# A change to a kernel

A Trainium2 kernel in raw Bass. Each change is traced through the code before it is run; then its result is given, and at the end why.

## The inputs

From the reference program:

~~~python
D_MODEL = 1024
BATCH = 1
SEQ = 1024
DEPTH = 2
DEC_BATCH = 8
DEC_SEQ = 4
PAST_LEN = 2048
PAGE_SIZE = 128
N_EVEN = (DEPTH + 1) // 2
N_ODD = DEPTH // 2
W_CONV = D_MODEL // 2
CONV_WIDTH = 31
N_HEADS = 8
HEAD_DIM = 64
KV_HEADS = 2
GROUP = N_HEADS // KV_HEADS
W_ATTN = N_HEADS * HEAD_DIM
KV_W = 2 * KV_HEADS * HEAD_DIM
CMP_STRIDE = 16
CMP_BLOCK = 2 * CMP_STRIDE
SEL_BLOCK = 64
N_SEL = 16
WINDOW = 512
Q_BLOCK = 128
W_POOL = D_MODEL
POOL_WINDOWS = (2, 4, 8, 16)
N_POOL_GROUPS = 4
POOL_GROUP_W = W_POOL // N_POOL_GROUPS
POOL_MAX = 16
LN_EPS = 1e-5
NEG_INF = -1e30
SEL_FORCE = 1e9
DEEPNORM_ALPHA = (2 * DEPTH) ** 0.25
DEEPNORM_BETA = (8 * DEPTH) ** -0.25
EVEN_SPLITS = (W_CONV, W_CONV, W_CONV, W_ATTN, KV_W, KV_W, KV_W, 3 * N_HEADS, W_ATTN)
E_IN = 3 * W_CONV + 2 * W_ATTN + 3 * KV_W + 3 * N_HEADS
kernel_name = 'hybrid_conv_nsa_pool_decoder_step'
~~~

The reference program's inputs, by name, type and shape:

~~~text
x_prompt: float32 [1, 1024, 1024]
x_sample: float32 [8, 4, 1024]
cache_kv_cmp: float32 [1, 160, 128, 2, 2, 64]
cache_kv_sel: float32 [1, 160, 128, 2, 2, 64]
state_win_kv: float32 [1, 8, 512, 2, 2, 64]
state_conv: float32 [1, 8, 30, 512]
state_pool: float32 [1, 8, 15, 1024]
page_table: int32 [8, 16]
w_in_even: float32 [1, 1024, 3352]
w_cmp: float32 [1, 32, 2, 2, 64]
conv_w: float32 [1, 31, 512]
conv_b: float32 [1, 512]
conv_ln_g: float32 [1, 512]
conv_ln_b: float32 [1, 512]
w_out_even: float32 [1, 1024, 1024]
w_in_odd: float32 [1, 1024, 2048]
w_pool_grp: float32 [1, 4, 256, 256]
pool_scale: float32 [1, 1024]
w_out_odd: float32 [1, 1024, 1024]
ln_g: float32 [2, 1024]
ln_b: float32 [2, 1024]
~~~

## The kernel

This version passes the check below. Parts that the changes do not touch are left out, as marked.

~~~python
from contextlib import ExitStack
import numpy as np
import concourse.bass as bass
from concourse import mybir
F32 = mybir.dt.float32
F32R = mybir.dt.float32r
BF16 = mybir.dt.bfloat16
I32 = mybir.dt.int32
ALU = mybir.AluOpType
ACT = mybir.ActivationFunctionType
AX = mybir.AxisListType.X
P = 128
D = 1024
SEQ = 1024
DB, DS = 8, 4
NSAMP = DB * DS
T = SEQ + NSAMP
CH = T // 3
KT = D // P
# ... lines 20 to 24 left out
PAST, PAGE = 2048, 128
# ... lines 26 to 30 left out
NBLK = PAST // SELB
NFREE = NBLK - 2
NPICK = 16 - 3
WIN = 512
# ... lines 35 to 43 left out
VW = PMAX - 1 + SEQ
VS = PMAX - 1 + DS
# ... lines 46 to 56 left out
def program(nc, x_prompt, x_sample, cache_kv_cmp, cache_kv_sel, state_win_kv, state_conv, state_pool, page_table,
# ... lines 58 to 61 left out
    with ctx:
# ... lines 63 to 72 left out
        PS = ctx.enter_context(nc.psum_tensor("PS", [P, 8, 512], F32))
# ... lines 74 to 76 left out
        Q = at("Q", [P, 4, T], F32, 67584)
# ... lines 78 to 113 left out
        STAT = const("STAT", [P, 48])
# ... lines 115 to 117 left out
        CWT = SM[:, 0:136].rearrange("p (i k) -> p i k", i=4)
# ... lines 119 to 151 left out
        TM = at("TM", [P, NTT, 768], F32, 164832)
        def values_copied(eng):
            eng.wait_ge(s_tma, 3)
            eng.wait_ge(s_tmv, 2)
# ... lines 156 to 184 left out
        def sp_program(sp):
# ... lines 186 to 219 left out
            for t in range(DS):
                sp.dma_start(gate_dram[:, :, t, :], GTOK[t:NSAMP:DS, 8, :].rearrange("p (g c) -> p g c", c=3)).then_inc(s_gd, 16)
            sp.wait_ge(s_gd, 16 * DS)
            for a in range(2):
                sp.dma_start(GR[:, a, :], gate_dram[4 * a:4 * a + 4].rearrange("b g t c -> (b g t) c")).then_inc(s_gr, 16)
# ... lines 225 to 241 left out
        def low(eng, m):
            n = width(m)
            eng.wait_ge(s_wh, m + 1)
            eng.tensor_tensor(WL[:, m % 2, :, 0:n], WRAW[:, m % 2, :, 0:n], WH[:, m % 2, :, 0:n].bitcast(F32),
                              ALU.subtract).then_inc(s_wl, 1)
        def pool_program(po):
            k = [0]
            def link(ins):
                k[0] += 1
                ins.then_inc(s_pool, 1)
                po.wait_ge(s_pool, k[0])
# ... lines 253 to 262 left out
            def gather(n):
# ... lines 264 to 291 left out
            for i in range(4):
                po.wait_ge(s_ys, i + 1)
                po.tensor_tensor(Y[:, i, :], Y[:, i, :], AG[i][:, :], ALU.mult).then_inc(s_ya, 1)
# ... lines 295 to 299 left out
        def act_program(act):
# ... lines 301 to 363 left out
            def deviation(c):
                act.wait_ge(s_sqr, 4 * c + 4)
                act.activation(RSTD[:, c, :], PS[:, LN_BANK[1][c], 0:CH], ACT.Sqrt, bias=EPSC[:, :]).then_inc(s_stdc, 1)
# ... lines 367 to 380 left out
            for m in range(NM + 1):
# ... lines 382 to 384 left out
                if m in (3, 4, 6, 8):
                    i = (3, 4, 6, 8).index(m)
                    act.wait_ge(s_u, i + 1)
                    act.activation(Y[:, i, 0:SEQ], U[:, i, 0:SEQ], ACT.Identity, bias=CWT[:, i, CW:CW + 1],
                                   scale=CWT[:, i, 0:1]).then_inc(s_tap0, 1)
# ... lines 390 to 395 left out
                elif m == 20:
                    act.wait_ge(s_ut, 1)
                    act.activation(UROW[0:CW - 1, 0, :], PS[0:CW - 1, 6, :], ACT.Copy).then_inc(s_ue, 1)
                    act.activation(UROW[:, 1, :], PS[0:NSAMP, 7, :], ACT.Copy).then_inc(s_ue, 1)
# ... lines 400 to 402 left out
                elif m == 23:
                    act.wait_ge(s_gt, 1)
                    act.activation(GTOK[:, 0:8, :], PS[:, 7, 0:192].rearrange("p (t g) -> p t g", g=24), ACT.Copy)
                    act.activation(GTOK[0:NSAMP, 8, :], PS[0:NSAMP, 7, 192:216], ACT.Copy).then_inc(s_gtok, 1)
# ... lines 407 to 425 left out
            act.activation(TM[0:NSAMP, 8, 384:768], PS[0:NSAMP, 7, 0:384], ACT.Copy).then_inc(s_tma, 1)
            act_late(act)
        def dve_program(v):
            k = [0]
            def link(ins):
                k[0] += 1
                ins.then_inc(s_dve, 1)
                v.wait_ge(s_dve, k[0])
# ... lines 434 to 479 left out
            def compress_prompt():
                v.wait_ge(s_ev, 2 + M_KV + 2)
                for x in range(2):
# ... lines 483 to 489 left out
                    v.tensor_tensor(KCT[:, x, 0:NCP], AB[:, 0:NCP], AB[:, 65:128], ALU.add).then_inc(s_kct, 1)
# ... lines 491 to 509 left out
            TAPS = [(pair, t, i) for pair in range(2) for t in range(1, CW) for i in (2 * pair, 2 * pair + 1)]
            done = [0]
            def taps(n):
                for c in range(done[0], min(done[0] + n, len(TAPS))):
                    pair, t, i = TAPS[c]
# ... lines 515 to 519 left out
                    v.scalar_tensor_tensor(dst, src, CWT[:, i, t:t + 1], dst, ALU.mult, ALU.add).then_inc(s_cv, 1)
# ... lines 521 to 550 left out
            for c in range(3):
# ... lines 552 to 554 left out
                for i in range(4):
                    v.tensor_tensor(Y[:, i, cols], Y[:, i, cols], RSTD[:, c, :], ALU.mult).then_inc(s_yn, 1)
# ... lines 557 to 560 left out
        def pe_program(pe):
# ... lines 562 to 703 left out
            for n in range(5):
                if n == 4:
                    pe.wait_ge(s_stdc, 3)
                    for j, x in enumerate((3, 4, 5)):
                        ins = pe.transpose(PS[0:NSAMP, 7, j * P:j * P + P], KV[:, x, SEQ:T], ident[:, :])
# ... lines 709 to 717 left out
        (s_sc, s_nm, s_exp, s_rc, s_scl, s_tpt, s_pted, s_ptea, s_pv, s_om, s_oh, s_ol) = sems(
            "s_sc", "s_nm", "s_exp", "s_rc", "s_scl", "s_tpt", "s_pted", "s_ptea", "s_pv", "s_om", "s_oh", "s_ol")
# ... lines 720 to 725 left out
        NMX, DEN, RCP = (STAT[:, 12 * i:12 * i + 12] for i in range(3))
        CMPB, SELBR, WINB = 0, 1, 2
        UNITS = [(qt, gp, br) for qt in range(SEQ // P) for gp in range(2) for br in (SELBR, WINB, CMPB)]
        NP = 2 * len(UNITS)
        NO = 2 * (SEQ // P)
        QBD = at("QBD", [P, DB, 32], F32, 122496)
        SE = at("SE", [P, 64], F32, 124320)
        GR = STAT[:, 36:42].rearrange("p (a c) -> p a c", a=2)
        TCOL = SE[:, 6:7]
        C4 = SE[:, 7:11]
# ... lines 736 to 741 stand in the diff
        LOW = at("LOW", [P, 8], F32, 125376)
        GSM = at("GSM", [P, P], F32, 192480)
        LT = at("LT", [P, NFREE, NFREE], F32, 114048)
        RG = at("RG", [P, NFREE, NFREE], F32, 192480)
        RE = at("RE", [P, NFREE, NFREE], F32, 196096)
        RING = at("RING", [P, 2, 4096], F32, 126720)
        KTS = at("KTS", [P, 2, 512], F32, 114048)
        SS = at("SS", [P, PAST + NSAMP], F32, 192480)
        SW = at("SW", [P, WIN + NSAMP], F32, 200800)
# ... lines 751 to 753 left out
        M32, CNT, SCR = (TM[:, 2 * i:2 * i + 2, 256:288] for i in range(3))
        def window(b):
            return TM[:, 4 * (b % 2):4 * (b % 2) + 4, 0:256]
        (s_qbd, s_gr, s_wc0, s_wc1, s_cnm, s_cex, s_pcn, s_pcg, s_rank, s_snm, s_eex, s_ern, s_esc, s_pvb, s_lt,
         s_gsm2, s_xf, s_xe) = sems(
            "s_qbd", "s_gr", "s_wc0", "s_wc1", "s_cnm", "s_cex", "s_pcn", "s_pcg", "s_rank", "s_snm", "s_eex",
            "s_ern", "s_esc", "s_pvb", "s_lt", "s_gsm2", "s_xf", "s_xe")
        s_wc = [s_wc0, s_wc1]
        s_ring = sems("s_ring0", "s_ring1")
        def key_tiles(u):
            qt, _, br = UNITS[u]
            return {SELBR: list(range(qt + 1)), WINB: list(range(max(0, qt - 4), qt + 1)), CMPB: [0]}[br]
        def nkeys(u):
            return NCP if UNITS[u][2] == CMPB else P * len(key_tiles(u))
        def banks_each(u):
            return -(-nkeys(u) // 512)
        def probs(u, x, k0, n):
            return {SELBR: PRS, WINB: PRW, CMPB: PRC}[UNITS[u][2]][:, x, k0:k0 + n]
        def mask_of(u):
            qt, _, br = UNITS[u]
            n = nkeys(u)
            if br == CMPB:
                return mask_cmp[:, 56 - 8 * qt:56 - 8 * qt + NCP]
# ... lines 777 to 864 stand in the diff
            n = banks_each(j // 4)
            nxt = (nxt + n - 1) // n * n % NB
            row_waits.append(max(holder.get(nxt + i, -1) for i in range(n)))
            row_bank.append(nxt)
# ... lines 869 to 894 stand in the diff
                    v, rows = {SELBR: (TM[:, kt, 384 + hb:384 + hb + HD], P), WINB: (TM[:, kt, 640 + hb:640 + hb + HD], P),
                               CMPB: (VC[0:NCP, hb:hb + HD], NCP)}[br]
# ... lines 897 to 906 stand in the diff
            def sample(x):
                if x[0] == "csc":
                    pe.wait_ge(s_qbd, 1)
                    pe.wait_ge(s_kcts, 1)
                    for b in range(DB):
                        ins = pe.matmul(PS[rows_of(b), 7, b // 4 * P:b // 4 * P + NCS], QBD[:, b, :], KCTS[:, b, 0:NCS],
                                        start=True, stop=True)
                    ins.then_inc(s_xf, 1)
                elif x[0] == "gs":
# ... lines 916 to 921 left out
                elif x[0] == "pct":
# ... lines 923 to 927 left out
                elif x[0] == "kt":
                    _, b, i = x
# ... lines 930 to 949 left out
                elif x[0] == "pt":
                    _, gi, i = x
                    r = grp_rows(gi)
                    bank7_free(x)
                    pe.wait_ge(s_esc, 2 * gi + (2 if i == 2 else 1))
                    if i < 2:
                        for c in range(8):
                            ins = pe.transpose(PS[:, 7, 64 * c:64 * c + 64], SS[r, (8 * i + c) * P:(8 * i + c + 1) * P], ident[r, r])
                    else:
                        for c in range(4):
                            pe.transpose(PS[:, 7, 64 * c:64 * c + 64], SW[r, c * P:c * P + P], ident[r, r])
                        pe.transpose(PS[0:NSAMP, 7, 256:320], SS[r, PAST:PAST + NSAMP], ident[r, r])
                        ins = pe.transpose(PS[0:NSAMP, 7, 320:384], SW[r, WIN:WIN + NSAMP], ident[r, r])
                    ins.then_inc(s_xf, 1)
                elif x[0] == "pv":
                    _, gi, part = x
                    if part == 0:
                        bank7_free(("pv", gi, PV_PARTS - 1))
                    terms = []
                    for n in range(23):
                        for b in (2 * gi, 2 * gi + 1):
# ... lines 971 to 975 left out
                            elif n < 22:
                                v0 = 384 + 256 * (n - 20)
                                p, w = PTN[:, n - 20, c0:c0 + 32], TM[0:NSAMP, 8, v0:v0 + P]
                            else:
                                p, w = PTC[0:NCS, b // 4, rows_of(b)], VCN[0:NCS, b, :]
                            terms.append((n, b, p, w))
                    for n, b, p, w in terms[12 * part:12 * part + 12]:
                        ins = pe.matmul(PS[rows_of(b), 7, 0:P], p, w, start=(n == 0), stop=(n == 22))
                    if part == PV_PARTS - 1:
                        ins.then_inc(s_pvb, 1)
                elif x[0] == "ot":
# ... lines 987 to 994 stand in the diff
                    u = p // 2
                    qt, gp, br = UNITS[u]
                    g = 2 * gp + p % 2
                    k0, nk = P * key_tiles(u)[0], nkeys(u)
                    for b in range(0, nk, 512):
                        w = min(512, nk - b)
                        for h in range(2):
                            hb, j = HD * h, 2 * p + h
                            if b == 0 and row_waits[j] >= 0:
                                pe.wait_ge(s_exp, row_waits[j] + 1)
                            keys = {SELBR: KV[hb:hb + HD, 2, :], WINB: KV[hb:hb + HD, 4, :], CMPB: KCT[hb:hb + HD, 0, :]}[br]
                            ins = pe.matmul(PS[:, row_bank[j] + b // 512, 0:w], Q[hb:hb + HD, g, tok(qt)],
# ... lines 1007 to 1015 stand in the diff
                        pe.wait_ge(*evac_count(t - 2))
                    for h in range(2):
                        for gl in range(2):
# ... lines 1019 to 1031 stand in the diff
            rows = NCP if UNITS[u][2] == CMPB else P
# ... lines 1033 to 1047 stand in the diff
                    for a in range(2):
# ... lines 1049 to 1060 stand in the diff
                    if x[0] == "pct":
                        ins = copy(PTC[:, :, :], PS[:, 7, 0:2 * P].rearrange("p (a r) -> p a r", a=2))
                    elif x[0] == "kt":
                        act.wait_ge(s_rank, 2)
                        ins = copy(KTS[:, x[1] % 2, :], PS[:, 7, :])
                    elif x[2] < 2:
                        ins = copy(PTS[:, 8 * x[2]:8 * x[2] + 8, :], PS[:, 7, :].rearrange("p (j r) -> p j r", j=8))
                    else:
# ... lines 1069 to 1080 stand in the diff
            def recip(p):
                c = stat(p, 0)
                d = DEN[:, c:c + 2]
                v.wait_ge(s_exp, 2 * p + 2)
                if UNITS[p // 2][2] == CMPB:
                    link(v.tensor_scalar(d, d, 1e-30, None, ALU.max))
                v.reciprocal(RCP[:, c:c + 2], d).then_inc(s_rc, 1)
            def lowest(out, in0, mask, acc):
                return v.tensor_tensor_reduce(out=out, in0=in0, in1=mask, scale=-SCALE, scalar=1e27, op0=ALU.add, op1=ALU.min,
                                              accum_out=acc)
            def sample(x):
                if x[0] == "cmax":
                    v.wait_ge(s_xf, filled[("csc",)])
                    v.memset(PC[:, :, NCS:P], 0.0)
                    for a in range(2):
                        ins = v.tensor_reduce(EMX[:, a:a + 1], PS[:, 7, a * P:a * P + NCS], AX, ALU.max)
                    link(ins)
                    v.tensor_scalar(ENM[:, 0:2], EMX[:, 0:2], -SCALE, None, ALU.mult).then_inc(s_cnm, 1)
                elif x[0] == "cnorm":
                    for a in range(2):
                        v.wait_ge(s_cex, a + 1)
                        link(v.reciprocal(ERC[:, a:a + 1], EDN[:, a:a + 1]))
                        v.tensor_scalar(PC[:, a, 0:NCS], PC[:, a, 0:NCS], ERC[:, a:a + 1], None, ALU.mult).then_inc(s_pcn, 1)
                elif x == ("take", ("gs",)):
                    v.wait_ge(s_gr, 32)
                    link(v.memset(M32[:, :, :], 0.0))
                    v.wait_ge(s_xf, filled[("gs",)])
                    for a in range(2):
                        ins = v.tensor_reduce(SCR[:, a, :], PS[:, 7, a * P:a * P + P].rearrange("p (k e) -> p k e", e=4)[:, :, 0:3],
                                              AX, ALU.add)
                    ins.then_inc(s_xe, 1)
                    for a in range(2):
                        v.tensor_scalar(PC[:, a, :], PC[:, a, :], GR[:, a, 0:1], None, ALU.mult).then_inc(s_pcg, 1)
                    v.wait_ge(s_pcg, 2)
                elif x[0] == "rank":
                    _, a, n = x
                    me = SCR[:, a, 1:1 + NFREE].unsqueeze(2).to_broadcast([P, NFREE, NFREE])
                    other = SCR[:, a, 1:1 + NFREE].unsqueeze(1).to_broadcast([P, NFREE, NFREE])
# ... lines 1119 to 1130 stand in the diff
                        v.wait_ge(s_rank, a + 1)
                elif x[0] == "low":
                    gi = x[1]
                    r = grp_rows(gi)
                    v.wait_ge(*emptied(("new", gi)))
                    v.tensor_reduce(ENM[r, 2:3], LOW[r, 0:5], AX, ALU.min)
# ... lines 1137 to 1143 stand in the diff
                    gi = x[1]
                    r, a = grp_rows(gi), gi // 2
                    if x[0] == "pv":
                        v.wait_ge(s_pvb, gi + 1)
                        v.tensor_copy(OS[r, a, :], PS[r, 7, 0:P]).then_inc(s_xe, 1)
                        return
                    v.wait_ge(s_xf, filled[x] - len([y for y in BANK7[:filled[x]] if y[0] == "pv"]))
                    if x[0] == "sc" and x[2] < 4:
                        i = x[2]
                        lowest(SS[r, i * 512:i * 512 + 512].rearrange("p (j n) -> p j n", j=4),
                               PS[r, 7, :].rearrange("p (j n) -> p j n", j=4),
                               M128[r, a, :].unsqueeze(1).to_broadcast([64, 4, P]), LOW[r, i:i + 1]).then_inc(s_xe, 1)
                    elif x[0] == "sc":
                        oldest = PS[r, 7, :].rearrange("p (k n) -> p k n", k=4)[:, :, 0]
                        link(v.tensor_tensor(oldest, oldest, WM4[r, :], ALU.add))
                        lowest(SW[r, 0:WIN], PS[r, 7, :], MASKC[r, 0:WIN], LOW[r, 5:6]).then_inc(s_xe, 1)
                    elif x[0] == "new":
                        lowest(SS[r, PAST:], PS[r, 7, 0:NSAMP], NEWM[r, a, :], LOW[r, 4:5])
                        lowest(SW[r, WIN:], PS[r, 7, NSAMP:2 * NSAMP], NEWM[r, a, :], LOW[r, 6:7]).then_inc(s_xe, 1)
                    else:
                        a = x[1]
                        for h in range(2):
                            hb = HD * h
                            o = BG[hb:hb + HD, :, SEQ + 16 * a:SEQ + 16 * a + 16].rearrange("p g (b t) -> p b g t", t=DS)
                            src = PS[hb:hb + HD, 7, 0:P].rearrange("p (b h g t) -> p b h g t", b=4, h=2, g=GROUP)[:, :, h]
# ... lines 1169 to 1188 stand in the diff
                        .then_inc(s_om, 1)
                elif ev[0] == "H":
# ... lines 1191 to 1196 stand in the diff
                    sample(ev)
            v.wait_ge(s_om, NO)
            v.wait_ge(*emptied(BANK7[-1]))
            v.sem_inc(s_done_attn, 1)
        (s_masks,) = sems("s_masks")
        def pool_masks(po, link):
            po.wait_ge(s_urow, 16 * (1 + DB))
            link(po.memset(MASKC[:, :], 0.0))
            link(po.affine_select(out=MASKC[:, SEQ - P:SEQ], in_=MASKC[:, SEQ - P:SEQ], compare_op=ALU.is_ge, fill=NEG, base=0,
                                  pattern=[[-1, P]], channel_multiplier=1))
            link(po.memset(MASKW[:, :], 0.0))
            link(po.affine_select(out=MASKW[:, 0:P], in_=MASKW[:, 0:P], compare_op=ALU.is_ge, fill=NEG, base=-1,
                                  pattern=[[1, P]], channel_multiplier=-1))
            link(po.affine_select(out=MASKW[:, WIN:WIN + P], in_=MASKW[:, WIN:WIN + P], compare_op=ALU.is_ge, fill=NEG, base=0,
# ... lines 1211 to 1214 left out
            for g in range(GROUP):
                link(po.affine_select(out=GSM[:, :].rearrange("p (a g t) -> p a g t", g=GROUP, t=DS),
                                      in_=GSM[:, :].rearrange("p (a g t) -> p a g t", g=GROUP, t=DS),
                                      compare_op=ALU.not_equal, fill=1.0, base=-DS * g,
                                      pattern=[[-16, 8], [0, GROUP], [-1, DS]], channel_multiplier=1))
            po.sem_inc(s_gsm2, 1)
        def pool_attention(po, link):
            def gather(b):
                po.indirect_dma_start(out=RING[:, b % 2, :], out_offset=None, in_=sel_chunks,
# ... lines 1224 to 1230 stand in the diff
                    u = p // 2
                    qt, gp, br = UNITS[u]
                    po.wait_ge(s_rc, p + 1)
                    for h in range(2):
                        c = (GROUP * h + 2 * gp + p % 2) * 3 + br
                        x = probs(u, 2 * (p % 2) + h, 0, nkeys(u))
# ... lines 1237 to 1250 stand in the diff
                    if ev[1]:
                        po.wait_ge(s_pvb, ev[1])
                    else:
                        po.wait_ge(s_al, 4)
                    for b in (2 * ev[1], 2 * ev[1] + 1):
                        gather(b)
# ... lines 1257 to 1261 left out
        def dve_queries(v, link):
            v.wait_ge(s_tmt, 5)
            link(v.memset(QBD[:, :, :], 0.0))
            for h in range(2):
                hb = HD * h
                ins = v.tensor_copy(QBD[hb:hb + HD, :, 16 * h:16 * h + 16].rearrange("p b (g t) -> p b g t", g=GROUP),
                                    Q[hb:hb + HD, :, SEQ:T].rearrange("p g (b t) -> p b g t", t=DS))
            ins.then_inc(s_qbd, 1)
        def dve_prep(v, link):
# ... lines 1271 to 1274 left out
            v.tensor_scalar(WM4, C4, TCOL, NEG, ALU.is_le, ALU.mult)
            link(v.tensor_scalar(NM4, C4, TCOL, NEG, ALU.is_gt, ALU.mult))
            new = NEWM[:, :, :].rearrange("p a (b t) -> p (a b) t", t=DS)
            link(v.tensor_tensor(new, new, NM4.unsqueeze(1).to_broadcast([P, 2 * DB, DS]), ALU.add))
        (s_iota,) = sems("s_iota")
        def pool_prep(po, link):
# ... lines 1281 to 1283 left out
            new = NEWM[:, :, :].rearrange("p a (b t) -> p a b t", t=DS)
# ... lines 1285 to 1290 left out
            po.affine_select(out=LT[:, :, :], in_=LT[:, :, :], compare_op=ALU.is_ge, fill=0.0, base=-1,
                             pattern=[[1, NFREE], [-1, NFREE]], channel_multiplier=0).then_inc(s_lt, 1)
        def act_join(act):
            act.wait_ge(s_sc, 2 * NP)
# ... lines 1295 to 1300 left out
        def dve_join(v):
            def low(tt):
# ... lines 1303 to 1315 left out
        R = [at("R0", [P, 3, D], F32, 134144), at("R1", [P, 3, D], F32, 139520)]
# ... lines 1317 to 1320 left out
        OUT = dict(zip(names, sems(*[f"s_o_{n}" for n in names])))
        LEFT = dict(wor0=48, wor1=48, wor2=48, wor3=48, woh=KT, wol=KT // 2, gb=32, xr0=16 * 5, xr1=16 * 4, y=NTT, res=NTT, var=NTT, std=NTT,
                    aff=NTT, xt=0, xh=0, xl=0, st0=48, st1=48, st2=48)
        def wait_out(eng, layer, name, value):
            eng.wait_ge(OUT[name], value + (LEFT[name] if layer else 0))
        def wait_wol(eng, layer, kk):
            if layer:
                wait_out(eng, 1, "wol", kk + 1)
            else:
                eng.wait_ge(OUT[("wol", "wod")[kk % 2]], kk // 2 + 1)
# ... lines 1331 to 1366 left out
        def sp_out_tiles(sp, layer):
            s = OUT
            for tt in range(NTT):
# ... lines 1370 to 1374 left out
                sp.dma_start(RES_OUT[layer](tt), R[layer][0:n, tt % 3, :]).then_inc(s[f"st{tt % 3}"], 16)
# ... lines 1376 to 1448 left out
        def dve_out(v, link, layer):
            s = OUT
            def low(tt):
# ... lines 1452 to 1457 left out
            for tt in range(NTT):
# ... lines 1459 to 1474 left out
                v.tensor_scalar(st[:, 14:15], st[:, 13:14], EPS, None, ALU.add).then_inc(s["var"], 1)
# ... lines 1476 to 1480 left out
                v.scalar_tensor_tensor(r, r, st[:, 15:16], GB[0:n, 1, :], ALU.mult, ALU.add).then_inc(s["aff"], 1)
            if layer == 0:
                v.memset(V[:, :, 0:PMAX - 1], 0.0).then_inc(s_hist, 1)
# ... lines 1484 to 1504 left out
        V = at("V", [P, KT, VW + DB * VS], F32, 67584)
# ... lines 1506 to 1552 left out
        def pe_mixer(pe):
# ... lines 1554 to 1570 left out
            def two(pair):
                for slot in range(2):
                    pe.wait_ge(s_wl2, pair * 2 + (slot + 1))
                    pe.wait_ge(s_ev2, pair * 2 + (slot + 1))
# ... lines 1575 to 1610 left out
        def act_mixer(act):
# ... lines 1612 to 1619 left out
            for m in range(NM2):
# ... lines 1621 to 1641 left out
                if m == VLAST_AFTER + 2:
# ... lines 1643 to 1646 left out
                    for ct in range(2):
                        act.activation(D0H[:, ct, 0:SEQ], V[:, ct, PMAX - 1:VW], ACT.Copy)
                        act.activation(D0H[:, ct, SEQ:T].rearrange("p (b t) -> p b t", b=DB),
                                       samples(V[:, ct, VW:])[:, :, PMAX - 1:VS], ACT.Copy).then_inc(s_d0h, 1)
            for ct in range(2, KT):
                act.wait_ge(s_d, ct + 1)
                act.activation(XH[:, ct, 0:SEQ], V[:, ct, PMAX - 1:VW], ACT.Copy)
                act.activation(XH[:, ct, SEQ:T].rearrange("p (b t) -> p b t", b=DB),
                               samples(V[:, ct, VW:])[:, :, PMAX - 1:VS], ACT.Copy).then_inc(s_dh, 1)
# ... lines 1656 to 1672 left out
        def dve_mixer(v, link):
# ... lines 1674 to 1687 left out
            for ct in range(KT):
# ... lines 1689 to 1692 left out
                v.tensor_copy(VLAST[:, ct, 15:47].rearrange("p (b t) -> p b t", b=DB),
                              samples(V[:, ct, VW:])[:, :, PMAX - 1:VS]).then_inc(s_vl, 1)
# ... lines 1695 to 1710 left out
            v.tensor_copy(VROW[:, 1, :], flat(PS[0:NSAMP, 6:8, :])).then_inc(s_ve, 1)
            for ct in range(2):
                v.wait_ge(s_d0h, ct + 1)
                v.tensor_tensor(D0L[:, ct, 0:SEQ], V[:, ct, PMAX - 1:VW], D0H[:, ct, 0:SEQ].bitcast(F32), ALU.subtract)
                v.tensor_tensor(D0L[:, ct, SEQ:T].rearrange("p (b t) -> p b t", b=DB),
                                samples(V[:, ct, VW:])[:, :, PMAX - 1:VS],
                                D0H[:, ct, SEQ:T].bitcast(F32).rearrange("p (b t) -> p b t", b=DB), ALU.subtract).then_inc(s_d0l, 1)
            v.wait_ge(s_mm2, NM2)
            v.sem_inc(s_d, KT)
            for ct in range(2, KT):
                v.wait_ge(s_dh, ct - 1)
                v.tensor_tensor(XL[:, ct, 0:SEQ], V[:, ct, PMAX - 1:VW], XHf[:, ct, 0:SEQ], ALU.subtract)
                v.tensor_tensor(XL[:, ct, SEQ:T].rearrange("p (b t) -> p b t", b=DB),
                                samples(V[:, ct, VW:])[:, :, PMAX - 1:VS],
                                XHf[:, ct, SEQ:T].rearrange("p (b t) -> p b t", b=DB), ALU.subtract).then_inc(s_dl, 1)
            for ct in range(KT + 2):
                if ct < KT:
                    v.wait_ge(s_gm, ct + 1)
                    gt = GT[:, ct, :].rearrange("p (a c) -> p a c", a=3)
                    v.scalar_tensor_tensor(gt, PS[:, 3 * (ct % 2):3 * (ct % 2) + 3, 0:CH], PSC[:, ct:ct + 1], gt, ALU.mult,
                                           ALU.mult).then_inc(s_ge, 1)
# ... lines 1732 to 1747 left out
            pool_out_weights(po, 0)
            pool_mixer_weights(po)
            pool_out_weights(po, 1)
        def act_late(act):
            act_attention(act)
            act_join(act)
# ... lines 1754 to 1760 stand in the diff
            dve_mixer(v, link)
            dve_out(v, link, 1)
        def pe_late(pe):
            pe_attention(pe)
            pe.wait_ge(s_done_attn, 1)
            pe_out(pe, 0)
# ... lines 1767 to 1770 left out
        def _(sp):
            sp_program(sp)
        @block.gpsimd
        def _(po):
            pool_program(po)
        @block.scalar
        def _(act):
            act_program(act)
        @block.vector
        def _(v):
            dve_program(v)
        @block.tensor
        def _(pe):
# ... lines 1784 to 1790 left out
def kernel(**inputs):
# ... lines 1792 to 1795 left out
    for name in _INS:
        a = np.ascontiguousarray(inputs[name])
        arrays["in_" + name] = a
        args.append(nc.dram_tensor("in_" + name, a.shape, mybir.dt.from_np(a.dtype), kind="ExternalInput").ap())
    for i, shape in enumerate(_OUTS):
        args.append(nc.dram_tensor(f"out_{i}", shape, F32, kind="ExternalOutput").ap())
# ... lines 1802 to 1804 left out
~~~

## The check

Each version is built for the chip and then run in the instruction-level simulator with its race detector on. The run must end, and the outputs must be finite and agree with the reference within bounds. A version can fail by a data race, a semaphore race, a deadlock, NaN or inf, wrong values, a read of memory that it has not written, or a refusal by the build. The simulator fills memory that was never written with NaN and refuses most reads of bytes that still belong to an earlier tile.

## Change 1, to the kernel above

~~~diff
--- before.py
+++ after.py
@@ -736,6 +736,7 @@
         NM4 = SE[:, 11:15]
         WM4 = SE[:, 15:19]
         EMX, ENM, EDN, ERC = (SE[:, 27 + 4 * i:31 + 4 * i] for i in range(4))
+        EDN2 = SE[:, 44:45]
         TI = at("TI", [P, 8], I32, 124320 + 256)
         NEWM = at("NEWM", [P, 2, NSAMP], F32, 124608)
         PTN = at("PTN", [NSAMP, 2, 64], F32, 124864)
@@ -777,88 +778,6 @@
             if br == WINB and qt >= 4:
                 return MASKW[:, :]
             return MASKC[:, SEQ - n:SEQ]
-        PV_PARTS = 4
-        SAMPLE = [(("csc",), 6000, 1600), (("cmax",), 0, 0), (("cexp",), 0, 0), (("cnorm",), 0, 0),
-                   (("gs",), 4000, 600), (("take", ("gs",)), 0, 0), (("pct",), 1500, 300), (("take", ("pct",)), 0, 0)]
-        SAMPLE += [(("rank", a, n), 2000, 0) for a in range(2) for n in range(3)]
-        for gi in range(4):
-            for i in range(5):
-                for b in (2 * gi, 2 * gi + 1):
-                    first = i == 0 and b == 2 * gi
-                    SAMPLE += [(("kt", b, i), (16000 if gi else 2000) if first else 1000, 600), (("take", ("kt", b, i)), 0, 0)]
-                SAMPLE += [(("sc", gi, i), 1000, 700), (("take", ("sc", gi, i)), 0, 0)]
-            SAMPLE += [(("new", gi), 1000, 500), (("take", ("new", gi)), 0, 0),
-                       (("low", gi), 0, 0), (("sexp", gi), 500, 0), (("srec", gi), 2500, 0), (("sscale", gi), 0, 0)]
-            for i in range(3):
-                SAMPLE += [(("pt", gi, i), 1000 if i else 2500, 700), (("take", ("pt", gi, i)), 0, 0)]
-            SAMPLE += [(("pv", gi, k), 100 if k else 1000, 1600) for k in range(PV_PARTS)]
-            if gi < 3:
-                SAMPLE.append((("gather", gi + 1), 0, 0))
-            SAMPLE.append((("take", ("pv", gi, PV_PARTS - 1)), 0, 0))
-            if gi % 2:
-                SAMPLE += [(("ot", gi // 2), 1000, 300), (("take", ("ot", gi // 2)), 0, 0)]
-        BANK7 = [x[1] for x, _, _ in SAMPLE if x[0] == "take"]
-        BANK7.insert(0, ("csc",))
-        filled = {x: n + 1 for n, x in enumerate(BANK7)}
-        def emptied(x):
-            if x == ("csc",):
-                return s_cex, 2
-            return s_xe, filled[x] - (filled[x] > filled[("csc",)])
-        ORDER = []
-        turn_unit, unit_last_turn, scores_end = [], {}, {}
-        todo = [(u, i) for u in range(len(UNITS)) for i in range(len(key_tiles(u)))]
-        at_ns, pair, since, later, to_exp, to_rcp, scaled = 0, 0, 0, [], [], [], -1
-        nxt_sample, sample_at = 0, SAMPLE[0][1]
-        LAG = 5000
-        FIRST_H = 4
-        while pair < NP or todo or nxt_sample < len(SAMPLE):
-            if pair == NP and not todo:
-                at_ns = max(at_ns, sample_at)
-            while nxt_sample < len(SAMPLE) and sample_at <= at_ns:
-                x, _, cost = SAMPLE[nxt_sample]
-                ORDER.append(x)
-                at_ns += cost
-                nxt_sample += 1
-                if nxt_sample < len(SAMPLE):
-                    sample_at = at_ns + SAMPLE[nxt_sample][1]
-            if pair == NP and not todo:
-                ORDER += later
-                later = []
-                continue
-            u, i = todo[0] if todo else (len(UNITS), 0)
-            slot_free = pair < NP and (pair // 2 < 3 or pair // 2 - 3 < u)
-            ready = todo and scaled >= 2 * u + 1 and (at_ns - scores_end[u] >= LAG or not slot_free)
-            exp_now, rcp_now, to_rcp, to_exp = to_exp, to_rcp, to_exp, []
-            if ready and (since < 2 or not slot_free):
-                ORDER.append(("T", len(turn_unit), u, i))
-                turn_unit.append(u)
-                unit_last_turn[u] = len(turn_unit) - 1
-                todo.pop(0)
-                at_ns += 1050
-                since += 1
-                turned_branch = UNITS[u][2] == CMPB
-            else:
-                ORDER.append(("S", pair))
-                at_ns += nkeys(pair // 2) * 2 + 150
-                if pair % 2:
-                    scores_end[pair // 2] = at_ns
-                to_exp = [pair]
-                pair += 1
-                since = 0
-                turned_branch = False
-            ORDER += [("E", p) for p in exp_now] + [("C", p) for p in rcp_now]
-            scaled = max([scaled] + rcp_now)
-            if pair == NP and to_exp:
-                ORDER += [("C", p) for p in to_rcp] + [("E", NP - 1), ("C", NP - 1)]
-                scaled, to_exp, to_rcp = NP - 1, [], []
-            ORDER += later
-            later = [("O", u // 3)] if turned_branch else []
-            if pair == NP and not todo:
-                ORDER.append(("F",))
-        ORDER += later
-        for n, x in enumerate([("H", i) for i in range(4)] + [("gather", 0), ("prep",)]):
-            ORDER.insert(FIRST_H + 2 * n, x)
-        ORDER.insert(FIRST_H + 40, ("prep2",))
         NB = 4
         row_bank, row_waits, holder, nxt = [], [], {}, 0
         for j in range(2 * NP):
@@ -869,26 +788,131 @@
             for i in range(n):
                 holder[nxt + i] = j
             nxt = (nxt + n) % NB
+        TURNS = [(u, i) for u in range(len(UNITS)) for i in range(len(key_tiles(u)))]
+        unit_last_turn = {u: t for t, (u, i) in enumerate(TURNS)}
+        PV_PARTS = 4
+        todo = {e: {} for e in ("PE", "DVE", "ACT", "POOL")}
+        def step(engine, kind, what, ns, *after):
+            todo[engine].setdefault(kind, []).append((what, ns, [x for x in after if x]))
+        for p in range(NP):
+            u, n = p // 2, nkeys(p // 2)
+            step("PE", "S", ("S", p), 100 + 3.44 * n, *{("E", w // 2, w % 2) for w in row_waits[2 * p:2 * p + 2] if w >= 0})
+            for h in range(2):
+                step("DVE", "M", ("M", p, h), 180 + 1.13 * n, ("S", p))
+                step("ACT", "E", ("E", p, h), 250 + 0.84 * n, ("M", p, h), ("T", unit_last_turn[u - 3]) if u >= 3 else None)
+            step("DVE", "R", ("R", p), 170 if UNITS[u][2] != CMPB else 450, ("E", p, 1))
+            step("POOL", "C", ("C", p), 660 + 1.7 * n, ("R", p))
+        for t, (u, i) in enumerate(TURNS):
+            step("PE", "T", ("T", t), 520, ("C", 2 * u), ("C", 2 * u + 1), ("P", t - 2) if t >= 2 else None)
+            step("PE", "V", ("V", t), 550, ("P", t), ("O", u // 3 - 2) if u % 3 == 0 and i == 0 and u >= 6 else None)
+        for n in range(NO):
+            step("DVE", "O", ("O", n), 420, ("V", unit_last_turn[3 * n + 2]))
+        step("DVE", "Q", ("queries",), 1800)
+        for i in range(4):
+            step("DVE", "H", ("H", i), 1250)
+        BANK7 = []
+        bank7 = [None]
+        def fill(x, ns, *after):
+            step("PE", "X", x, ns, bank7[0], *after)
+            if x[0] != "pv" or x[2] == PV_PARTS - 1:
+                BANK7.append(x)
+        def take(engine, x, ns, *after):
+            step(engine, "X", ("take", x), ns, x, *after)
+            bank7[0] = ("take", x)
+        fill(("csc",), 1200, ("queries",))
+        step("DVE", "X", ("cmax",), 800, ("csc",))
+        step("ACT", "X", ("cexp",), 750, ("cmax",))
+        bank7[0] = ("cexp",)
+        step("DVE", "X", ("cnorm",), 800, ("cexp",))
+        fill(("gs",), 800, ("cnorm",))
+        take("DVE", ("gs",), 1400)
+        fill(("pct",), 400, ("take", ("gs",)))
+        take("ACT", ("pct",), 450)
+        step("POOL", "X", ("gather", 0), 2000, ("H", 3))
+        step("POOL", "X", ("prep",), 3300)
+        step("DVE", "X", ("prep2",), 1000, ("prep",))
+        for a in range(2):
+            for n in range(6):
+                step("DVE", "X", ("rank", a, n), 1050 if n < 4 else 800, ("prep",))
+        for gi in range(4):
+            for i in range(5):
+                for b in (2 * gi, 2 * gi + 1):
+                    fill(("kt", b, i), 520, ("gather", gi))
+                    take("ACT", ("kt", b, i), 600, ("rank", 1, 5))
+                fill(("sc", gi, i), 1000)
+                take("DVE", ("sc", gi, i), 770 if i < 4 else 920)
+            fill(("new", gi), 350)
+            take("DVE", ("new", gi), 550)
+            step("DVE", "X", ("low", gi), 330)
+            for k in range(3):
+                step("ACT", "X", ("sexp", gi, k), 1100 if k < 2 else 920, ("low", gi))
+            step("DVE", "X", ("srec", gi), 400, ("sexp", gi, 2))
+            for k in range(2):
+                step("POOL", "X", ("sscale", gi, k), 810 if k else 2080, ("srec", gi))
+            for i in range(3):
+                fill(("pt", gi, i), 550, ("sscale", gi, i // 2))
+                take("ACT", ("pt", gi, i), 600)
+            for k in range(PV_PARTS):
+                fill(("pv", gi, k), 1350 if k < PV_PARTS - 1 else 1000)
+                bank7[0] = None
+            take("DVE", ("pv", gi, PV_PARTS - 1), 250)
+            if gi < 3:
+                step("POOL", "X", ("gather", gi + 1), 2000, ("pv", gi, PV_PARTS - 1))
+            if gi % 2:
+                fill(("ot", gi // 2), 200)
+                take("DVE", ("ot", gi // 2), 450)
+        URGENT = {"PE": "XSVT", "DVE": "PRMOQXH", "ACT": "PEX", "POOL": "CX"}
+        HANDOVER = 130
+        order = {e: [] for e in todo}
+        now, end, copies, copier = dict.fromkeys(todo, 0), {}, {"DVE": [], "ACT": []}, []
+        while any(todo[e][k] for e in todo for k in todo[e]) or copies["DVE"] or copies["ACT"]:
+            first = None
+            for e in todo:
+                for rank, kind in enumerate(URGENT[e]):
+                    if kind == "P":
+                        if not copies[e]:
+                            continue
+                        t = copies[e][0]
+                        what, ns, after = ("P", t), 690 if e == "DVE" else 600, [("T", t)] + ([("V", t - 2)] if t >= 2 else [])
+                    elif todo[e].get(kind):
+                        what, ns, after = todo[e][kind][0]
+                    else:
+                        continue
+                    if all(x in end for x in after):
+                        begin = max([now[e]] + [end[x] + (13000 if x[0] == "gather" else HANDOVER) for x in after])
+                        if first is None or (begin, rank if e == first[2] else -1) < first[:2]:
+                            first = (begin, rank, e, kind, what, ns)
+            begin, _, e, kind, what, ns = first
+            now[e] = end[what] = begin + ns
+            order[e].append(what)
+            (copies[e] if kind == "P" else todo[e][kind]).pop(0)
+            if kind == "T":
+                free = {c: max(now[c], end[what]) + ns * (1 + len(copies[c])) for c, ns in (("DVE", 690), ("ACT", 600))}
+                copier.append(min(("ACT", "DVE"), key=free.get))
+                copies[copier[-1]].append(what[1])
+        filled = {x: n + 1 for n, x in enumerate(BANK7)}
+        def emptied(x):
+            if x == ("csc",):
+                return s_cex, 2
+            return s_xe, filled[x] - (filled[x] > filled[("csc",)])
         def scores_of(p, h):
             u, b0 = p // 2, row_bank[2 * p + h]
             return flat(PS[:, b0:b0 + banks_each(u), :])[:, 0:nkeys(u)]
         def stat(p, h):
             return 2 * (p % 6) + h
         def evac_count(t):
-            return (s_pted, t // 2 + 1) if t % 2 == 0 else (s_ptea, t // 2 + 1)
+            return s_pted if copier[t] == "DVE" else s_ptea, copier[:t + 1].count(copier[t])
         def rows_of(b):
             return slice(32 * (b % 4), 32 * (b % 4) + 32)
         def grp_rows(gi):
             return slice(64 * (gi % 2), 64 * (gi % 2) + 64)
         def pe_attention(pe):
-            pending = [None]
             def values(t, u, i):
                 qt, gp, br = UNITS[u]
                 pe.wait_ge(*evac_count(t))
                 first = br == SELBR and i == 0
-                n = 2 * qt + gp
-                if first and n:
-                    pe.wait_ge(s_om, n)
+                if first and u >= 6:
+                    pe.wait_ge(s_om, u // 3 - 1)
                 kt = key_tiles(u)[i]
                 for h in range(2):
                     hb = HD * h
@@ -897,10 +921,6 @@
                     ins = pe.matmul(PS[hb:hb + HD, 6, 256 * gp:256 * gp + 256], v, PT[0:rows, t % 2, 256 * h:256 * h + 256],
                                     start=first, stop=(br == CMPB))
                 ins.then_inc(s_pv, 1)
-            def flush():
-                if pending[0]:
-                    values(*pending[0])
-                pending[0] = None
             def bank7_free(x):
                 if filled[x] > 1:
                     pe.wait_ge(*emptied(BANK7[filled[x] - 2]))
@@ -987,8 +1007,9 @@
                     bank7_free(x)
                     pe.transpose(PS[:, 7, 0:P], OS[:, x[1], :], ident[:, :]).then_inc(s_xf, 1)
             pe.wait_ge(s_ev, 2 + NM + 1)
-            for ev in ORDER:
-                if ev == ("S", 1):
+            values_from = next(p for p in range(NP) if max(row_bank[2 * p:2 * p + 2]) + banks_each(p // 2) > 3)
+            for ev in order["PE"]:
+                if ev == ("S", values_from):
                     values_copied(pe)
                 if ev[0] == "S":
                     p = ev[1]
@@ -1007,9 +1028,9 @@
                                             keys[:, k0 + b:k0 + b + w], start=True, stop=True)
                             if b + w == nk:
                                 ins.then_inc(s_sc, 1)
-                    flush()
                 elif ev[0] == "T":
-                    _, t, u, i = ev
+                    t = ev[1]
+                    u, i = TURNS[t]
                     pe.wait_ge(s_scl, 4 * u + 4)
                     cols = NCP if UNITS[u][2] == CMPB else P
                     if t >= 2:
@@ -1019,13 +1040,12 @@
                             c = 256 * h + P * gl
                             ins = pe.transpose(PS[0:cols, 4 + t % 2, c:c + P], probs(u, 2 * gl + h, i * P, cols), ident[:, :])
                     ins.then_inc(s_tpt, 1)
-                    flush()
-                    pending[0] = (t, u, i)
-                elif ev[0] == "F":
-                    flush()
+                elif ev[0] == "V":
+                    values(ev[1], *TURNS[ev[1]])
                 else:
                     sample(ev)
-        def evacuate_turn(eng, copy, t, u, sem):
+        def evacuate_turn(eng, copy, t, sem):
+            u = TURNS[t][0]
             eng.wait_ge(s_tpt, t + 1)
             if t >= 2:
                 eng.wait_ge(s_pv, t - 1)
@@ -1033,15 +1053,13 @@
             copy(PT[0:rows, t % 2, :], PS[0:rows, 4 + t % 2, :]).then_inc(sem, 1)
         def act_attention(act):
             copy = lambda o, i: act.activation(o, i, ACT.Copy)
-            def exponential(p):
-                u = p // 2
-                if u >= 3:
+            def exponential(p, h):
+                u, c = p // 2, stat(p, h)
+                if u >= 3 and h == 0:
                     act.wait_ge(s_tpt, unit_last_turn[u - 3] + 1)
-                for h in range(2):
-                    c = stat(p, h)
-                    act.wait_ge(s_nm, 2 * p + h + 1)
-                    act.activation(probs(u, 2 * (p % 2) + h, 0, nkeys(u)), scores_of(p, h), ACT.Exp, bias=NMX[:, c:c + 1],
-                                   scale=-1.0, accum_out=DEN[:, c:c + 1]).then_inc(s_exp, 1)
+                act.wait_ge(s_nm, 2 * p + h + 1)
+                act.activation(probs(u, 2 * (p % 2) + h, 0, nkeys(u)), scores_of(p, h), ACT.Exp, bias=NMX[:, c:c + 1],
+                               scale=-1.0, accum_out=DEN[:, c:c + 1]).then_inc(s_exp, 1)
             def sample(x):
                 if x[0] == "cexp":
                     act.wait_ge(s_cnm, 1)
@@ -1049,12 +1067,12 @@
                         act.activation(PC[:, a, 0:NCS], PS[:, 7, a * P:a * P + NCS], ACT.Exp, bias=ENM[:, a:a + 1], scale=SCALE,
                                        accum_out=EDN[:, a:a + 1]).then_inc(s_cex, 1)
                 elif x[0] == "sexp":
-                    gi = x[1]
+                    _, gi, k = x
                     r = grp_rows(gi)
                     act.wait_ge(s_snm, gi + 1)
-                    for i, t in enumerate((SS, SW)):
-                        act.activation(t[r, :], t[r, :], ACT.Exp, bias=ENM[r, 2 + i:3 + i], scale=-1.0,
-                                       accum_out=EDN[r, 2 + i:3 + i]).then_inc(s_eex, 1)
+                    half = (PAST + NSAMP) // 2
+                    t, i, total = ((SS[r, 0:half], 2, EDN[r, 2:3]), (SS[r, half:], 2, EDN2[r, :]), (SW[r, :], 3, EDN[r, 3:4]))[k]
+                    act.activation(t, t, ACT.Exp, bias=ENM[r, i:i + 1], scale=-1.0, accum_out=total).then_inc(s_eex, 1)
                 elif x[0] == "take" and x[1][0] in ("pct", "kt", "pt"):
                     x = x[1]
                     act.wait_ge(s_xf, filled[x] - len([y for y in BANK7[:filled[x]] if y[0] == "pv"]))
@@ -1069,12 +1087,11 @@
                         copy(PTW[:, :, :], PS[:, 7, 0:256].rearrange("p (j r) -> p j r", j=4))
                         ins = copy(PTN[:, :, :], PS[0:NSAMP, 7, 256:384].rearrange("p (j r) -> p j r", j=2))
                     ins.then_inc(s_xe, 1)
-            for ev in ORDER:
+            for ev in order["ACT"]:
                 if ev[0] == "E":
-                    exponential(ev[1])
-                elif ev[0] == "T":
-                    if ev[1] % 2:
-                        evacuate_turn(act, copy, ev[1], ev[2], s_ptea)
+                    exponential(*ev[1:])
+                elif ev[0] == "P":
+                    evacuate_turn(act, copy, ev[1], s_ptea)
                 else:
                     sample(ev)
         def dve_attention(v, link):
@@ -1119,12 +1136,15 @@
                     if n == 0:
                         v.wait_ge(s_lt, 1)
                         link(v.tensor_tensor(RE[:, :, :], other, me, ALU.is_equal))
+                    elif n == 1:
                         link(v.tensor_tensor(RE[:, :, :], RE[:, :, :], LT[:, :, :], ALU.mult))
-                    elif n == 1:
+                    elif n == 2:
                         link(v.tensor_tensor(RG[:, :, :], other, me, ALU.is_gt))
+                    elif n == 3:
                         link(v.tensor_tensor(RG[:, :, :], RG[:, :, :], RE[:, :, :], ALU.add))
+                    elif n == 4:
+                        link(v.tensor_reduce(CNT[:, a, 0:NFREE], RG[:, :, :], AX, ALU.add))
                     else:
-                        link(v.tensor_reduce(CNT[:, a, 0:NFREE], RG[:, :, :], AX, ALU.add))
                         link(v.tensor_scalar(M32[:, a, 1:1 + NFREE], CNT[:, a, 0:NFREE], NPICK - 0.5, NEG, ALU.is_gt, ALU.mult))
                         v.tensor_copy(M128[:, a, :].rearrange("p (k e) -> p k e", e=4),
                                       M32[:, a, :].unsqueeze(2).to_broadcast([P, NBLK, 4])).then_inc(s_rank, 1)
@@ -1137,7 +1157,8 @@
                     v.tensor_reduce(ENM[r, 3:4], LOW[r, 5:7], AX, ALU.min).then_inc(s_snm, 1)
                 elif x[0] == "srec":
                     r = grp_rows(x[1])
-                    v.wait_ge(s_eex, 2 * x[1] + 2)
+                    v.wait_ge(s_eex, 3 * x[1] + 3)
+                    link(v.tensor_tensor(EDN[r, 2:3], EDN[r, 2:3], EDN2[r, :], ALU.add))
                     v.reciprocal(ERC[r, 2:4], EDN[r, 2:4]).then_inc(s_ern, 1)
                 elif x[0] == "take" and x[1][0] in ("sc", "new", "pv", "ot"):
                     x = x[1]
@@ -1169,20 +1190,17 @@
                             ins = v.tensor_tensor(o, src, o, ALU.mult)
                         ins.then_inc(s_xe, 1)
             v.wait_ge(s_masks, 1)
-            for ev in ORDER:
-                if ev[0] == "S":
-                    p = ev[1]
-                    c = stat(p, 0)
-                    for h in range(2):
-                        v.wait_ge(s_sc, 2 * p + h + 1)
-                        lowest(scores_of(p, h), scores_of(p, h), mask_of(p // 2), NMX[:, c + h:c + h + 1]).then_inc(s_nm, 1)
-                elif ev[0] == "C":
+            for ev in order["DVE"]:
+                if ev[0] == "M":
+                    _, p, h = ev
+                    v.wait_ge(s_sc, 2 * p + h + 1)
+                    lowest(scores_of(p, h), scores_of(p, h), mask_of(p // 2), NMX[:, stat(p, h):stat(p, h) + 1]).then_inc(s_nm, 1)
+                elif ev[0] == "R":
                     recip(ev[1])
-                elif ev[0] == "T":
-                    if ev[1] % 2 == 0:
-                        evacuate_turn(v, v.tensor_copy, ev[1], ev[2], s_pted)
+                elif ev[0] == "P":
+                    evacuate_turn(v, v.tensor_copy, ev[1], s_pted)
                 elif ev[0] == "O":
-                    qt, gp = ev[1] // 2, ev[1] % 2
+                    qt, gp, _ = UNITS[3 * ev[1]]
                     o = BG[:, 2 * gp:2 * gp + 2, tok(qt)]
                     v.wait_ge(s_pv, unit_last_turn[3 * ev[1] + 2] + 1)
                     v.tensor_tensor(o, PS[:, 6, 256 * gp:256 * gp + 256].rearrange("p (g t) -> p g t", g=2), o, ALU.mult)\
@@ -1191,6 +1209,8 @@
                     i = ev[1]
                     v.wait_ge(s_ah, i + 1)
                     v.tensor_tensor(XL[:, i, :], Y[:, i, :], XHf[:, i, :], ALU.subtract).then_inc(s_al, 1)
+                elif ev[0] == "queries":
+                    dve_queries(v, link)
                 elif ev[0] == "prep2":
                     dve_prep(v, link)
                 else:
@@ -1224,7 +1244,7 @@
                                       in_offset=bass.IndirectOffsetOnAxis(ap=idx[:, 40 + b:41 + b], axis=0))\
                     .then_inc(s_ring[b % 2], 16)
             scaled_pairs = 0
-            for ev in ORDER:
+            for ev in order["POOL"]:
                 if ev[0] == "C":
                     scaled_pairs += 1
                     p = ev[1]
@@ -1237,14 +1257,14 @@
                         po.tensor_scalar(x, x, RCP[:, stat(p, h):stat(p, h) + 1], GTOK[:, qt, c:c + 1], ALU.mult, ALU.mult)\
                             .then_inc(s_scl, 1)
                 elif ev[0] == "sscale":
-                    gi = ev[1]
+                    _, gi, i = ev
                     r, a = grp_rows(gi), gi // 2
+                    x = (SS, SW)[i]
                     po.wait_ge(s_ern, gi + 1)
                     po.wait_ge(s_scl, 2 * scaled_pairs)
-                    for i, x in enumerate((SS, SW)):
-                        po.tensor_scalar(x[r, :], x[r, :], ERC[r, 2 + i:3 + i], GR[r, a, 1 + i:2 + i], ALU.mult, ALU.mult)\
-                            .then_inc(s_esc, 1)
-                    po.wait_ge(s_esc, 2 * gi + 2)
+                    po.tensor_scalar(x[r, :], x[r, :], ERC[r, 2 + i:3 + i], GR[r, a, 1 + i:2 + i], ALU.mult, ALU.mult)\
+                        .then_inc(s_esc, 1)
+                    po.wait_ge(s_esc, 2 * gi + i + 1)
                 elif ev[0] == "prep":
                     pool_prep(po, link)
                 elif ev[0] == "gather":
@@ -1754,7 +1774,6 @@
             act_mixer(act)
             act_out(act, 1)
         def dve_late(v, link):
-            dve_queries(v, link)
             dve_attention(v, link)
             dve_join(v)
             dve_out(v, link, 0)
~~~

### Trace

1. The diff in order.
 - `EDN2 = SE[:, 44:45]`: a new SE column.
 - `SAMPLE`, the hand-made `ORDER`, `LAG` and `FIRST_H` go. A planner builds `order[engine]`, `copier`, `BANK7` and `filled` instead.
 - `evac_count` follows `copier`.
 - `values` waits `s_om` for `u // 3 - 1` instead of `n` (bank 6).
 - `flush`/`pending` become explicit V events, and `values_copied` moves to `values_from`.
 - `exponential` is per head.
 - `sexp` is cut in three (`s_eex`), `rank` in six, `sscale` in two (`s_esc`).
 - DVE runs M, R, P, O and `queries` as events, and `dve_queries` leaves `dve_late`.

2. EDN2. SE starts at 124320 with 64 fp32, ending at 124576, where TI begins. EMX, ENM, EDN and ERC take columns 27 to 43, so column 44 misses them and stays inside. Its writer is sexp k=1 with `accum_out=total`, and its reader is srec after `v.wait_ge(s_eex, 3 * x[1] + 3)`. For gi=0 the three increments give 3; for gi=3 they give 12, against a wait of 12. The in-place add is linked before the reciprocal. half = 2080/2 = 1040, so the two pieces cover SS exactly. Other users of SE may sit in left-out lines.

3. sscale and pt. Pool increments `s_esc` twice per gi and waits for 2gi+i+1. PE waits for 2gi+1 with i<2, which reads SS only, and for 2gi+2 with i=2, which reads SS and SW. The counts agree: gi=3 ends at 8.

4. rank. The linked operations are the same, one per event. n=0 writes RE after `s_lt`; n=1 multiplies by LT; n=2 writes RG at 192480, which overlaps GSM. DVE's X list keeps `take gs` ahead of every rank, and that take waits `s_xf` for the gs matmul, so GSM has been read. KTS overlaps LT, and `act.wait_ge(s_rank, 2)` guards every KTS copy. Closed.

5. Does moving `queries` starve or race anything? At time 0 PE offers S0 and DVE offers queries; the tie rule takes queries, which end at 1800. S0 runs 0 to 540 and S1 540 to 1080. csc may begin at 1930, whereas S2 needs E(0,·) and comes near 3100. PE therefore runs S0, S1, csc. DVE now waits `s_masks` first, but `pool_masks` waits only for `s_urow` in its printed lines, so no cycle appears. QBD is written after `s_tmt` reaches 5, as before. H comes after queries, so Pool's `s_al` wait still passes on that order.

6. `values_from`. Units 0 and 1 have 128 keys, one bank per row. Pair 0 takes banks 0 and 1 (1+1 is not >3), pair 1 takes banks 2 and 3 (3+1>3). The result is 1, the old place, ahead of csc in bank 7 and of T and V in banks 4 to 6.

7. Statistics slots `p % 6`. Pair 6 reuses pair 0's slots. E(6,0) waits `s_tpt` for unit 0's last turn; that T waited `s_scl` 4, Pool waited `s_rc`, and DVE had then read DEN. R(6) follows E(6,1), so RCP is safe too. NMX is rewritten by M(6), which follows S(6), and S(6) waits on `s_exp` of a row only a few rows back. Splitting by head keeps this, since h=0 comes first in the E list.

8. Evacuations. Each copier has its own FIFO and semaphore, and `copier[:t + 1].count(copier[t])` is the ordinal of t on that engine. T(t) waits for copy t-2 before it reuses bank 4+t%2; the copy waits `s_pv` t-1 before it reuses PT. For t=2 that is V(0) complete. Closed, whichever engine is picked.

9. Bank 7. Each fill depends on the previous take, and the real code keeps `bank7_free`. BANK7 has the old sequence: csc, gs, pct, kt, ..., with only the last pv part counted. `s_xe` increments from DVE and ACT stay chained through PE. Closed.

10. Can the planned orders deadlock? Each queue is filled only when an event's predecessors have ended, and the printed waits among attention engines match the listed predecessors: `s_scl`, `s_tpt`, `s_pv`, `s_om`, `s_xe`, `s_rank`, `s_al`. No cycle appears. SP's waits are left out.

11. Bank 6. V writes `PS[hb:hb + HD, 6, 256 * gp:256 * gp + 256]`; O reads `PS[:, 6, 256 * gp:...]` on DVE. Both gp values lie in the same bank, 1 KiB each, on all 128 partitions. The old wait for group n=2qt+gp was `s_om >= n`, so O(n-1) had finished. Now group n waits for n-1, which covers only O(n-2), the same columns. Groups 0 and 1 have no wait at all.

12. Is O(n-1) ordered before V of group n by another path? Take n=1, unit 3. O(0) waits `s_pv` for the last turn of unit 2. The next V on PE waits `evac_count(t)` and nothing on `s_om`. T for unit 3 waits `s_scl` 16, which needs R(7) on DVE. Could R(7) sit behind O(0)? At small qt it might. In late groups it need not: E may run three units ahead (`u - 3`), so R and C of the next unit can be done while SELBR and WINB of the current group still turn up to eight and five tiles. The next turn's copy goes to whichever of ACT or DVE is freer, and an ACT copy by itself gives no order with O. The model itself lists O(u//3 - 2), so it permits V(n) directly after the last V of n-1 while O starts 130 ns later.

13. Are disjoint columns enough? The Trainium skill's PSUM page says a TensorE write and a VectorE read in one bank and one 32-partition quadrant collide even at disjoint columns, raise PSUM_COLLISION, and must be guarded by bank and quadrant. V writes quadrants 0-1 and then 2-3; O reads all four. The hazard is real. The `has_written` bits are not: group n-1 has finished accumulating when the next `start=True` clears the bank, since that page has matmuls complete in program order.

14. Weighing: the slots, counts, splits and bank 7 close. Bank 6 does not, because a weakened `s_om` wait leaves PE writes of group n unordered with DVE's read of group n-1 in one bank. It depends on schedule for each group, but over 16 groups some pair should be unordered. The forecast is a PSUM bank conflict reported as a data race.

Verdict before the run: it fails with a data race (chance of passing: 21 in 100).

### Result

The version failed with a data race.

~~~text
PsumBankConflict: PSUM bank conflict (core 0): PE WRITE(PS) and the earlier DVE READ(PS) both use PSUM bank 6, partitions 0-31, and nothing orders them: the earlier instruction is DVE instruction #433 and engine PE is only synchronized with DVE instructions through #432.
Prior Instruction I-3424 : DVE TensorTensor wait:S[s_pv]>=3 out=[dt.float32@BG_52_set:[[4224, 128], [1056, 2], [1, 128]]] in=[dt.float32@PS_set+3072:[[4096, 128], [1, 256]], dt.float32@BG_52_set:[[4224, 128], [1056, 2], [1, 128]]] op=AluOpType.mult  update:S[s_om]++1
Current Instruction I-7577 :  PE Matmult wait:S[s_ptea]>=4 out=[dt.float32@PS_set+3328:[[4096, 64], [1, 256]]] in=[dt.float32@PT_107_set+512:[[1024, 128], [1, 256]], dt.float32@TM_103_set+384:[[6912, 128], [1, 64]]] start_tensor_calc=True stop_tensor_calc=False tile_size=(128, 64) tile_position=(0, 0) 
~~~

## Trying a fix

Steps 11 to 14 found it. In bank 6, DVE #433 is O(0), waiting `s_pv` >= 3; the PE write at PS+3328 is V(3), unit 3, waiting only `s_ptea` >= 4. `values` and planner both need O(u // 3 - 1), so their orders agree.

~~~diff
--- before.py
+++ after.py
@@ -805,5 +805,5 @@
         for t, (u, i) in enumerate(TURNS):
             step("PE", "T", ("T", t), 520, ("C", 2 * u), ("C", 2 * u + 1), ("P", t - 2) if t >= 2 else None)
-            step("PE", "V", ("V", t), 550, ("P", t), ("O", u // 3 - 2) if u % 3 == 0 and i == 0 and u >= 6 else None)
+            step("PE", "V", ("V", t), 550, ("P", t), ("O", u // 3 - 1) if u % 3 == 0 and i == 0 and u >= 3 else None)
         for n in range(NO):
             step("DVE", "O", ("O", n), 420, ("V", unit_last_turn[3 * n + 2]))
@@ -912,6 +912,6 @@
                 pe.wait_ge(*evac_count(t))
                 first = br == SELBR and i == 0
-                if first and u >= 6:
-                    pe.wait_ge(s_om, u // 3 - 1)
+                if first and u >= 3:
+                    pe.wait_ge(s_om, u // 3)
                 kt = key_tiles(u)[i]
                 for h in range(2):
~~~

Group n's first V now waits for n increments of `s_om`, so O(n-1) has finished reading bank 6. O(n) already waits for its group's last V, so both directions are ordered. The planner carries the same edge, which depends only on earlier turns and adds no cycle; without it the stronger wait could deadlock. The risk is a replanned order that meets a left-out wait, or a later race that this early failure hid. Passing is likelier than not. Chance of passing: 80 in 100.

The patched version passed the check.

The run confirms that waiting for O(n-1) removes the reported conflict and that the replanned queues finish; the patched version was not run on a chip. The patch cures the fault with no more order than needed. It gives up the overlap of a group's first V with the previous group's O, and restores the old wait count. No run tested the stronger wait without the planner hunk, so the need for that hunk is not proven. No other place to mend shows.

## Why change 1 failed

The rule comes from the Trainium skill's PSUM page: two engines may not touch one bank and quadrant at once, even at disjoint columns. Before the change, `pe.wait_ge(s_om, n)` with `n = 2 * qt + gp` kept a group's first value matmul behind O(n-1). On a chip an overlap raises PSUM_COLLISION and mostly corrupts the read, so harm is possible (not run).

The trace in hindsight. The trace's forecast was right, and by the true cause. Step 11 decided it: it compared the old wait for n with the new one for n-1 and saw both `gp` halves in bank 6.

Step 2 has a small slip: "take columns 27 to 43" is false. The last slice is 39:43, so the last column these four use is 42, and column 44 is still clear of them.

Step 12 left open whether R(7) sits behind O(0), "At small qt it might", and looked to late groups. The message settles it at group 1: R(7), which PE's `s_scl` 16 wait needs, came before O(0), or PE would have been ordered behind O(0) too. Its remark that an ACT copy by itself gives no order with O applies there, since ACT had copied turns 0 to 3. Its account of late groups has one false part: E of the next group's SELBR unit waits `s_tpt` for `unit_last_turn[u - 3]`, the last turn of the current group's SELBR unit, so only WINB and CMPB can still have turns left when R and C of that next unit are done. The WINB turns, up to five, still leave room for that.

The patched version passed, so the edge that step 14 called weakened was the one that failed the check. Steps 2, 5 and 10 rested partly on left-out lines.

To carry over. When a wait between two engines' accesses to PSUM is loosened, check whether any accesses that it no longer orders share a bank and quadrant, since disjoint columns do not separate two engines there.
